# A change to a kernel

A Trainium2 kernel in Tile. Each change is traced through the code before it is run; then its result is given, and at the end why.

## The inputs

From the reference program:

~~~python
D_MODEL = 1024
BATCH = 1
SEQ = 2048
DEPTH = 1
DEC_BATCH = 8
DEC_SEQ = 16
PAST_LEN = 512
CHUNK = 64
Q_BLOCK = 128
EPS = 1e-6
D_SSD = 512
SSD_HEAD_DIM = 64
N_SSD_HEADS = D_SSD // SSD_HEAD_DIM
N_SSD_GROUPS = 2
SSD_HEADS_PER_GROUP = N_SSD_HEADS // N_SSD_GROUPS
D_STATE = 128
SSD_CONV_W = 4
SSD_CONV_DIM = D_SSD + 2 * N_SSD_GROUPS * D_STATE
D_FOX = 512
FOX_HEAD_DIM = 64
N_FOX_HEADS = D_FOX // FOX_HEAD_DIM
FOX_SCALE = FOX_HEAD_DIM ** -0.5
D_MIX = D_SSD + D_FOX
IN_COLS = D_SSD + SSD_CONV_DIM + N_SSD_HEADS + 3 * D_FOX + N_FOX_HEADS
D_FF = 2816
FFN_CONV_W = 3
kernel_name = 'hymba_ssd_fox_convffn_stream_step'
_drawn_inputs = setup_inputs
def setup_inputs(seed: int = 0) -> dict:
    key = jax.random.key(seed)
    ks = jax.random.split(key, 24)
    f32 = jnp.float32
    nrm = lambda k, shape, s=1.0: jax.random.normal(k, shape, f32) * s
    dt0 = jnp.exp(jax.random.uniform(ks[12], (DEPTH, N_SSD_HEADS), f32) * (math.log(0.1) - math.log(0.001)) + math.log(0.001))
    return {
        'x_prompt': nrm(ks[0], (BATCH, SEQ, D_MODEL)),
        'x_sample': nrm(ks[1], (DEC_BATCH, DEC_SEQ, D_MODEL)),
        'cache_fox_k': nrm(ks[2], (DEPTH, DEC_BATCH, PAST_LEN, N_FOX_HEADS, FOX_HEAD_DIM)),
        'cache_fox_v': nrm(ks[3], (DEPTH, DEC_BATCH, PAST_LEN, N_FOX_HEADS, FOX_HEAD_DIM)),
        'cache_fox_logf': jax.nn.log_sigmoid(nrm(ks[4], (DEPTH, DEC_BATCH, PAST_LEN, N_FOX_HEADS)) + 3.0),
        'state_ssd': nrm(ks[5], (DEPTH, DEC_BATCH, N_SSD_HEADS, SSD_HEAD_DIM, D_STATE), 0.5),
        'state_ssd_conv': nrm(ks[6], (DEPTH, DEC_BATCH, SSD_CONV_W - 1, SSD_CONV_DIM)),
        'state_ffn_conv': nrm(ks[7], (DEPTH, DEC_BATCH, FFN_CONV_W - 1, 2 * D_FF)),
        'norm1_g': 1.0 + nrm(ks[8], (DEPTH, D_MODEL), 0.02),
        'w_in': nrm(ks[9], (DEPTH, D_MODEL, IN_COLS), D_MODEL ** -0.5),
        'ssd_conv_w': nrm(ks[10], (DEPTH, SSD_CONV_W, SSD_CONV_DIM), SSD_CONV_W ** -0.5),
        'ssd_conv_b': nrm(ks[11], (DEPTH, SSD_CONV_DIM), 0.02),
        'ssd_dt_bias': dt0 + jnp.log(-jnp.expm1(-dt0)),
        'ssd_a_log': jnp.log(jax.random.uniform(ks[13], (DEPTH, N_SSD_HEADS), f32, 1.0, 16.0)),
        'ssd_d': 1.0 + nrm(ks[14], (DEPTH, N_SSD_HEADS), 0.1),
        'ssd_norm_g': 1.0 + nrm(ks[15], (DEPTH, D_SSD), 0.02),
        'fox_f_bias': jax.random.uniform(ks[16], (DEPTH, N_FOX_HEADS), f32, 1.0, 5.0),
        'w_out': nrm(ks[17], (DEPTH, D_MIX, D_MODEL), D_MIX ** -0.5),
        'norm2_g': 1.0 + nrm(ks[18], (DEPTH, D_MODEL), 0.02),
        'w_up': nrm(ks[19], (DEPTH, D_MODEL, 2 * D_FF), D_MODEL ** -0.5),
        'ffn_conv_w': nrm(ks[20], (DEPTH, FFN_CONV_W, 2 * D_FF), FFN_CONV_W ** -0.5),
        'ffn_conv_b': nrm(ks[21], (DEPTH, 2 * D_FF), 0.02),
        'w_down': nrm(ks[22], (DEPTH, D_FF, D_MODEL), D_FF ** -0.5),
        'final_norm_g': 1.0 + nrm(ks[23], (D_MODEL,), 0.02),
    }
def setup_inputs(seed=0):
    import zlib
    import numpy as np
    out = dict(_drawn_inputs(seed))
    spreads = {}
    factors = {'cache_fox_logf': 8.203,
     'ssd_norm_g': 3.718,
     'norm2_g': 2.874,
     'ffn_conv_b': 4.457,
     'final_norm_g': 8.437}
    for name, (base, spread) in spreads.items():
        noise = np.random.default_rng([zlib.crc32(name.encode()), seed]).standard_normal(out[name].shape)
        drawn = base * np.exp(spread * noise) if base else spread * noise
        out[name] = __import__('jax').numpy.asarray(drawn.astype(out[name].dtype))
    for name, factor in factors.items():
        out[name] = (out[name] * factor).astype(out[name].dtype)
    return out
~~~

## The kernel

This version passes the check below. Parts that the changes do not touch are left out, as marked.

~~~python
from contextlib import ExitStack
import concourse.bass as bass
import concourse.tile as tile
from concourse import mybir
from concourse.masks import make_identity
from concourse._compat import with_exitstack
F32 = mybir.dt.float32
F32R = mybir.dt.float32r
BF16 = mybir.dt.bfloat16
AF = mybir.ActivationFunctionType
ALU = mybir.AluOpType
AX = mybir.AxisListType
PSUM = bass.MemoryType.PSUM
DRAM = bass.MemoryType.DRAM
P = 128
D = 1024
KT = D // P
SEQ = 2048
NB = 8
# ... lines 20 to 22 left out
NTILE = TOK // P
SMP = NTILE - 1
# ... lines 25 to 27 left out
NFF = FF // P
# ... lines 29 to 31 left out
PAD1 = 4
PAD2 = 2
NPART = 4
# ... lines 35 to 40 left out
KB = 4
DQ = "sass"
YB = 9
WB = 6
XB = 1
QB = 4
PB = 5
WA = 3
# ... lines 49 to 54 left out
def hybrid_step(ctx: ExitStack, tc: tile.TileContext, i: dict, o: dict):
    nc = tc.nc
    V, S, G, T = nc.vector, nc.scalar, nc.gpsimd, nc.tensor
    dma, dW, dS, dA = ({"s": nc.sync, "a": nc.scalar, "g": nc.gpsimd}[x].dma_start for x in DQ)
    ctx.enter_context(nc.allow_non_contiguous_dma(reason="small layout moves"))
    dram = ctx.enter_context(tc.tile_pool(name="dram", bufs=1, space=DRAM))
# ... lines 61 to 67 left out
    mix_d = dram.tile([NTILE, P, KT, P], F32, name="mix_d")
# ... lines 69 to 72 left out
    const = ctx.enter_context(tc.tile_pool(name="const", bufs=1))
    ident = const.tile([P, P], F32, name="ident")
# ... lines 75 to 78 left out
    cb = B.enter_context(tc.tile_pool(name="cb", bufs=1, side="right"))
    ones = cb.tile([P, P], F32, name="ones")
    V.memset(ones, 1.0)
    g1c = cb.tile([P, KT], F32, name="g1c")
    nc.scalar.dma_start(g1c, i["g1c"])
    def split(src, hi, lo, heng, leng):
        if heng is S:
            S.copy(hi, src)
        else:
            heng.tensor_copy(hi, src)
        leng.tensor_sub(lo, src, hi.bitcast(F32))
    def split2(src, hi, lo, leng):
        S.copy(hi, src)
        m = src.shape[1] // 2
        for c in (slice(0, m), slice(m, 2 * m)):
            leng.tensor_sub(lo[:, c], src[:, c], hi[:, c].bitcast(F32))
    def rsq(ss, n):
        G.tensor_scalar(ss, ss, 1.0 / n, EPS, op0=ALU.mult, op1=ALU.add)
        G.tensor_tensor(ss, ss, mhalf[:, 0:ss.shape[1]], op=ALU.pow)
# ... lines 98 to 108 left out
    psb = B.enter_context(tc.tile_pool(name="psb", bufs=1, space=PSUM, side="right"))
    ap_ = A.enter_context(tc.tile_pool(name="a", bufs=1, reuse_waits="tile"))
    psa = A.enter_context(tc.tile_pool(name="psa", bufs=1, space=PSUM, reuse_waits="tile"))
    def at(shape, tag, bufs, dt=F32):
        return ap_.tile(shape, dt, tag=tag, name=tag, bufs=bufs)
# ... lines 114 to 117 left out
    def bt_(shape, tag, bufs, dt=F32):
        return bp.tile(shape, dt, tag=tag, name=tag, bufs=bufs)
# ... lines 120 to 125 left out
    def a_head(p):
        first = p == 0
        prev = wins_of[p - 1][-1] if p else None
        wins_of[p] = []
        todo = []
        for e, w in enumerate(part_windows(p)):
            todo.append((e, w, w[0] // P, 2, PAD1, i["xTw"][w[0] // 256]))
            if w[2]:
                todo.append((e, w, SMP, 1, PAD1 + w[1] - w[0], i["xTs"]))
        def load(e, w, c0, n, col, xsrc):
            xTs = []
            for kk in range(0, KT, 4):
                xT = at([P, 4, 256], "qk" if first and e and n == 2 else "xT", 2)
                dma(xT[:, :, :n * P], xsrc[:, kk:kk + 4])
# ... lines 140 to 170 stand in the diff
            N = n * P
            if col == PAD1:
                W = win_width(w, PAD1)
                wt = at([P, 2, KT, W], f"nT{e}", 1, F32R)
                if not e and first:
                    V.memset(wt[:, :, :, 0:PAD1].bitcast(F32), 0.0)
                else:
                    pw, pt = wins_of[p][0] if e else prev
                    ed = PAD1 + pw[1] - pw[0]
                    V.tensor_copy(wt[:, :, :, 0:PAD1], pt[:, :, :, ed - PAD1:ed].bitcast(F32))
                wins_of[p].append((w, wt))
            wt = wins_of[p][e][1]
            pr = tpt()
            for c in range(n):
                T.matmul(pr[:, c * P:(c + 1) * P], ones, dgs[c], start=True, stop=True)
            for kk in range(0, KT, 4):
                xT = xTs[kk // 4]
                for k in range(4):
# ... lines 189 to 209 stand in the diff
        xTs = load(*todo[1])
        dgs = diagonals(ss[2:4])
        yield
        yield from rows(*todo[1], xTs, dgs)
        yield
    def gates(p, dtf):
        n = 5 if p == 0 else 4
        cs = [SMP] if p == 0 else []
        t = at([P, 5, 16], "g_t", 1)
        u = at([P, 5, 16], "g_u", 1)
        s = at([P, 5, 16], "g_s", 1)
        z = at([P, 5, 16], "g_z", 1)
        ac = at([P, 5, 16], "g_a", 1)
        t, u, s, z, ac = (x[:, :n] for x in (t, u, s, z, ac))
        V.tensor_add(t, dtf[:, :n], b16[:, None, :].to_broadcast([P, n, 16]))
# ... lines 225 to 230 stand in the diff
        V.tensor_mul(z, s, s)
# ... lines 232 to 237 stand in the diff
        ld = at([P, 5, 16], "g_ld", 1)[:, :n]
        V.tensor_mul(ld[:, :, 0:8], t[:, :, 0:8], abc[:, None, :].to_broadcast([P, n, 8]))
        V.tensor_scalar_mul(ld[:, :, 8:16], t[:, :, 8:16], -1.0)
        lf = at([P, 5, 8], "g_lf", 1)[:, :n]
        V.tensor_copy(lf, ld[:, :, 8:16])
# ... lines 243 to 248 stand in the diff
        T.matmul(pc[:, 128:192], ones, ld[:, 0:4].rearrange("p c x -> p (c x)"), start=True, stop=True)
        if p == 0:
            T.matmul(pc[:, 64:80], btri, ld[:, 4], start=True, stop=True)
            T.matmul(pc[:, 192:208], blk2, ld[:, 4], start=True, stop=True)
        ct = at([P, 2, 5, 16], "g_ct", 1)[:, :, :n]
        V.tensor_copy(ct, pc[:, 0:256].rearrange("p (a c x) -> p a c x", a=2, x=16)[:, :, :n])
        tp_ = at([P, 5, 8], "g_tp", 1)[:, :n]
        V.tensor_sub(tp_, ct[:, 1, :, 0:8], ct[:, 0, :, 0:8])
        regs = [(slice(0, 4), slice(4 * p, 4 * p + 4))] + ([(slice(4, 5), slice(SMP, SMP + 1))] if p == 0 else [])
        for a, b in regs:
            V.tensor_copy(dt_t[:, b], t[:, a, 0:8])
            V.tensor_copy(acs[:, b], ct[:, 0, a, 0:8])
# ... lines 261 to 266 stand in the diff
        pr = tpt()
        T.transpose(pr[0:8 * n, 0:P], an[:, 0:8 * n], ident)
        ar = at([40, P], "g_ar", 1)
        V.tensor_copy(ar[0:8 * n], pr[0:8 * n, 0:P])
        dS(ac_d[4 * p:4 * p + 4].rearrange("c h p -> (c h) p"), ar[0:32])
        if p == 0:
            dS(ac_d[SMP], ar[32:40])
        nf = at([P, 4, 8], "g_nf", 1)
        for c in range(4):
            V.scalar_tensor_tensor(nf[:, c], ct[:, 0, c, 8:16], -1.0, car, op0=ALU.mult, op1=ALU.subtract)
            V.tensor_add(car, car, ct[:, 1, c, 8:16])
        nh = at([P, 2, 32], "g_nh", 1, F32R)
        split(nf.rearrange("p c h -> p (c h)"), nh[:, 0], nh[:, 1], V, V)
        yield
        for a in range(2):
            pr = tpt()
            for c in range(4):
                T.transpose(pr[0:8, c * P:(c + 1) * P], nh[:, a, c * 8:(c + 1) * 8].bitcast(F32), ident)
# ... lines 285 to 293 left out
        T.matmul(pd[:, 0:64], ones, dm.rearrange("p b h -> p (b h)"), start=True, stop=True)
        S.activation(decs.rearrange("p b h -> p (b h)"), pd[:, 0:64], AF.Exp)
        clf = at([P, 512], "xT", 2)
        dma(clf[:, 0:256], i["clf"])
        pc = tpt()
        T.matmul(pc[:, 0:256], tri, clf[:, 0:256], start=True, stop=True)
        T.matmul(pc[:, 256:512], ones, clf[:, 0:256], start=True, stop=True)
        lcs = pc[:, 0:256].rearrange("p (b c h) -> p b c h", c=4, h=8)
        ltt = pc[:, 256:512].rearrange("p (b c h) -> p b c h", c=4, h=8)
        snf = at([P, 512], "xt", XB)[:, 0:256].rearrange("p (b h c) -> p b h c", h=8, c=4)
# ... lines 304 to 309 left out
        split(snf.rearrange("p b h c -> p (b h c)"), snh[:, 0], snh[:, 1], V, V)
        yield
        pr = tpt()
        for a in range(4):
            T.transpose(pr[:, a * P:(a + 1) * P], snh[:, a // 2, (a % 2) * P:(a % 2 + 1) * P].bitcast(F32), ident)
# ... lines 315 to 321 left out
        V.tensor_reduce(ow, ow8, op=ALU.add, axis=AX.X)
        V.scalar_tensor_tensor(ow, ct[:, 0, 4, 8:16], -1.0, ow, op0=ALU.mult, op1=ALU.subtract)
        owh = at([P, 2, 8], "g_owh", 1, F32R)
        split(ow, owh[:, 0], owh[:, 1], V, V)
        yield
        pr = tpt()
# ... lines 328 to 343 stand in the diff
                    a = PAD1 + (c * P if c != SMP else w[1]) - w[0]
                    for k in range(KT):
                        we = wm[k // 4][:, :, k % 4]
                        T.matmul(ps[:, :n], wt[:, 0, k, a:a + P], we[:, 0, :n], start=k == 0, stop=False)
                        T.matmul(ps[:, :n], wt[:, 0, k, a:a + P], we[:, 1, :n], start=False, stop=False)
                        T.matmul(ps[:, :n], wt[:, 1, k, a:a + P], we[:, 0, :n], start=False, stop=k == KT - 1)
                        if k == KT // 2 - 1:
# ... lines 351 to 356 stand in the diff
                vt = at([P, 256], "ev", 3)
                S.copy(vt, ps[:, 0:256])
                dS(o["v"][c][:, half * 256:(half + 1) * 256], vt)
                if half == 1:
                    V.tensor_copy(dtf[:, 4 if c == SMP else c % 4], ps[:, 256:272])
            return f
        def use_z(half):
            def f(ps, c):
                th = at([P, 256], "ev", 3)
                S.activation(th, ps[:, 0:256], AF.Tanh, scale=0.5)
                zt = at([P, 256], "ev", 3)
# ... lines 368 to 385 stand in the diff
                for k in range(KT):
                    wk = wt[:, :, k, PAD1 - pad:PAD1 - pad + W]
                    T.matmul(ps[:, :W], wc[:, 0, k, :], wk[:, 0], start=k == 0, stop=False)
                    T.matmul(ps[:, :W], wc[:, 0, k, :], wk[:, 1], start=False, stop=False)
                    T.matmul(ps[:, :W], wc[:, 1, k, :], wk[:, 0], start=False, stop=k == KT - 1)
                    if k == KT // 2 - 1:
# ... lines 392 to 397 stand in the diff
            def f(ps, w, W):
                n = w[1] - w[0]
                src = ps[:, 0:n]
                cc = slice(w[0] % 512, w[0] % 512 + n)
                S.activation(sp[:, 0, cc], src, AF.Copy, scale=sc)
                V.scalar_tensor_tensor(sp[:, 1, cc], src, sc, sp[:, 0, cc].bitcast(F32), op0=ALU.mult, op1=ALU.subtract)
                if kind:
                    kf = at([P, 256], "ev", 3)
                    S.copy(kf, src)
                    dS(kT_d[pair, :, w[0]:w[1]], kf)
                if w[2]:
                    st = at([P, 256], "ev", 3)
                    S.activation(st[:, 0:P], ps[:, W - P:W], AF.Copy, scale=sc)
                    dS((o["s_fox_kT"] if kind else qs_d)[pair], st[:, 0:P])
                if w[1] % 512:
                    return
                tt = slice(w[1] - 512, w[1])
                for e in range(2):
                    h = 2 * pair + e
                    hi, lo = (sp[e * 64:(e + 1) * 64, a].bitcast(F32) for a in range(2))
                    dS((k1_d if kind else q1_d)[h, 0, :, tt], hi if kind else lo)
                    dS((k1_d if kind else q1_d)[h, 1, :, tt], lo if kind else hi)
                    dS((k2_d if kind else q2_d)[h, 0:64, tt], hi)
            return f
        def use_x(ct):
            def f(ps, w, W):
                n = w[1] - w[0]
                ac = at([P, 384], "cac", 2)
                th = at([P, 384], "cth", 2)
                off = W - PAD1
                S.activation(ac[:, :off], ps[:, PAD1:W], AF.Identity, scale=cw1[:, ct, 3:4], bias=cw1[:, ct, 4:5])
                for j in range(3):
                    V.scalar_tensor_tensor(ac[:, 0:n], ps[:, 1 + j:1 + j + n], cw1[:, ct, j:j + 1], ac[:, 0:n],
                                           op0=ALU.mult, op1=ALU.add)
                if w[2]:
                    for j in range(3):
                        a = (3 - j) * NB
                        V.scalar_tensor_tensor(ac[:, n + a:off], ps[:, PAD1 + n:W - a], cw1[:, ct, j:j + 1], ac[:, n + a:off],
                                               op0=ALU.mult, op1=ALU.add)
                    V.tensor_add(ac[:, n:n + 24], ac[:, n:n + 24], sc1[:, ct].rearrange("p t b -> p (t b)"))
                S.activation(th[:, :off], ac[:, :off], AF.Tanh)
                V.scalar_tensor_tensor(th[:, :off], th[:, :off], 1.0, ac[:, :off], op0=ALU.add, op1=ALU.mult)
                c0 = w[0] // P
                dS(xb_d[c0:c0 + 2, :, ct, :].rearrange("c p t -> p c t"), th[:, 0:256].rearrange("p (c t) -> p c t", t=P))
                if w[2]:
                    dS(xb_d[SMP, :, ct, :], th[:, 256:384])
                    V.tensor_copy(cs1[:, ct, 3:27], ps[:, W - 24:W])
# ... lines 445 to 459 stand in the diff
    def ssd_chunk(c):
        smp = c == SMP
        xb = bt_([P, 8, P], "xb", 1)
        dma(xb, xb_d[c])
        zt = bt_([P, 512], "zt", 1)
# ... lines 465 to 470 stand in the diff
        pb = pss()
        for g in range(2):
            T.transpose(pb[:, g * P:(g + 1) * P], xb[:, 4 + g], ident)
        for g in range(2):
# ... lines 475 to 478 left out
        S.copy(bt, pb[:, 0:256])
# ... lines 480 to 486 left out
        for k in range(4):
            T.transpose(px[:, k * P:(k + 1) * P], xb[:, k], ident)
# ... lines 489 to 493 left out
        G.tensor_mul(h3(xe), h3(xd), b8(te[:, c]))
        yield
        yield
        py = pss()
        for h in range(8):
            for hf in range(2):
                T.matmul(py[hf * 64:(hf + 1) * 64, h * 64:(h + 1) * 64], sg[:, h, hf * 64:(hf + 1) * 64],
# ... lines 501 to 512 left out
        else:
            for b in range(NB):
                s0 = bt_([P, 512], "k12", KB)
                dma(s0, i["s0T"][b])
# ... lines 517 to 536 left out
        V.scalar_tensor_tensor(yt, yt, 0.5, zt, op0=ALU.mult, op1=ALU.mult)
        yield
        ss = bt_([P, 2], "ss", 2)
# ... lines 540 to 543 left out
        for g in range(2):
            gs = slice(g * 256, (g + 1) * 256)
# ... lines 546 to 554 left out
    def load_k(h, kb):
        k12 = bt_([P, 2, 528], "k12", KB, F32R)
# ... lines 557 to 560 left out
    def load_ks(h, kb):
        ks = bt_([P, 512], "ks", 3, F32R)
# ... lines 563 to 580 left out
    def s_phase(h, qb, done, rest):
# ... lines 582 to 584 left out
        for kb in range(qb + 1):
            ks = load_ks(h, kb)
# ... lines 587 to 614 left out
    late, chores, exps = [], [], []
# ... lines 616 to 620 left out
    def t_phase(h, qb, q12, yl, dn):
# ... lines 622 to 635 left out
        for kb in order:
            kk = load_k(h, kb)
            vr = load_v(h, kb)
            for jj in range(4):
# ... lines 640 to 649 left out
                first = kb == qb and jj == 0
                while len(late) >= (3 if late and late[0][0] == "first" else 2):
                    kind, a, x = late.pop(0)
                    if kind == "first":
                        a.append(psb.tile([P, 512], F32, tag="pv", name="pv", bufs=1))
# ... lines 655 to 657 left out
    def t_rest():
        while late:
            kind, a, x = late.pop(0)
# ... lines 661 to 663 left out
    def attention():
        done, rest = [], []
# ... lines 666 to 673 left out
        for n, (p, h) in enumerate(heads):
# ... lines 675 to 683 left out
            nxt = size[n + 1] if n + 1 < len(heads) else 0
            for _ in t_phase(h, p, done[n], yl, dn):
                k += 1
                if chores:
                    chores.pop(0)()
                while at_s < cum + size[n] + nxt * k // size[n] + LEAD:
                    next(ahead, None)
# ... lines 691 to 693 left out
            while len(done) <= n + 1 < len(heads):
                next(ahead, None)
        t_rest()
    def sample_attention():
        ex = bt_([P, 8, NT], "yt", 1)
        keep = bt_([P, NT], "keep", 1)
        G.affine_select(ex, bh3, pattern=[[-NT, 8], [-1, NT]], compare_op=ALU.is_ge, fill=0.0, base=0, channel_multiplier=1)
# ... lines 701 to 706 left out
        G.affine_select(e3, o3[0:8], pattern=[[-1, 8], [0, NT]], compare_op=ALU.is_equal, fill=0.0, base=0, channel_multiplier=1)
# ... lines 708 to 717 left out
        dma(qTs, qs_d.rearrange("j p t -> p j t"))
        kTs = bt_([P, 4, P], "yt", 1)
        dma(kTs, o["s_fox_kT"].rearrange("j p t -> p j t"))
        qbd = bt_([P, NB, 4, 2 * NT], "q12", QB)
        V.memset(qbd, 0.0)
        for e in range(2):
            rs = slice(e * 64, (e + 1) * 64)
            for j in range(4):
                V.tensor_copy(qbd[rs, :, j, e * NT:(e + 1) * NT], qTs[rs, j].rearrange("p (t b) -> p b t", b=NB))
        for b in range(NB):
            for a in range(2):
                dma(nfb[32 * a:32 * a + 8, 0:PAST].bitcast(F32), sf_d[a, b])
                V.tensor_copy(nfb[32 * a:32 * a + 8, PAST:], nfs[:, a].rearrange("p (t b) -> p b t", b=NB)[:, b])
            kT, vc = [], []
            for a in range(2):
                kt = bt_([P, 2, PAST + NT], "k12", KB)
                dma(kt[:, :, 0:PAST], i["ckT"][b, 2 * a:2 * a + 2].rearrange("j p k -> p j k"))
                V.tensor_copy(kt[:, :, PAST:], kTs.rearrange("p j (t b) -> p j b t", b=NB)[:, 2 * a:2 * a + 2, b])
                kT += [kt[:, 0], kt[:, 1]]
            vn = bt_([NT, 512], "yl", 2)
            dma(vn, o["v"][SMP].rearrange("(t b) d -> b t d", b=NB)[b])
            for a in range(2):
# ... lines 740 to 745 stand in the diff
                for j in range(4):
                    T.matmul(ps[e][32 * j:32 * j + 32, :HW], qbd[:, b, j], kT[j][:, cc], start=True, stop=False,
                             tile_position=(0, 32 * j))
                T.matmul(ps[e][:, :HW], eh, nfb[:, cc], start=False, stop=True)
# ... lines 750 to 756 left out
            for e in range(2):
                S.activation(pr[:, e * HW:(e + 1) * HW], ps[e][:, :HW], AF.Exp, bias=nm[:, 2:3], accum_out=nm[:, 3 + e:4 + e])
# ... lines 759 to 763 left out
            for c in range(4):
                T.transpose(pk[:, c * P:(c + 1) * P], pr[:, c * P:(c + 1) * P], ident)
            pT = bt_([P, 512], "pr", PB)
            S.copy(pT, pk)
            pk = pss()
            T.transpose(pk[0:NT, 0:P], pr[:, PAST:], ident)
# ... lines 770 to 772 left out
            pz = pss()
            for c in range(5):
                for j in range(4):
                    js = slice(j * P, (j + 1) * P)
                    T.matmul(pz[32 * j:32 * j + 32, 0:P], pT[:, c * P + 32 * j:c * P + 32 * j + 32] if c < 4 else pt5[:, 32 * j:32 * j + 32],
                             vc[c][:, js] if c < 4 else vn[:, js], start=c == 0, stop=c == 4, tile_position=(0, 32 * j))
            zs = bt_([P, 64], "zs", 2)
            V.tensor_scalar_mul(zs, pz[:, 0:64], nm[:, 6:7])
            V.scalar_tensor_tensor(zs, pz[:, 64:128], nm[:, 7:8], zs, op0=ALU.mult, op1=ALU.add)
            yield
            pk = pss()
            T.transpose(pk[0:64, 0:P], zs, ident)
            V.tensor_copy(ys.rearrange("p h (t b) -> p h t b", b=NB)[:, :, :, b], pk[0:64, 0:P].rearrange("p (h t) -> p h t", t=NT))
            yield
# ... lines 787 to 793 stand in the diff
            raws[k] = op.tile([P, D], F32, tag="raw", name="raw", bufs=2)
            dma(raws[k], i["w_out"][0, k * P:(k + 1) * P, :])
        load(0)
        load(1)
# ... lines 798 to 815 stand in the diff
        def part(e, k):
            cc = slice(e * 512, (e + 1) * 512)
            T.matmul(ps[e], mx[:, 0, k], wo[k][:, 0, cc], start=k == 0, stop=False)
            T.matmul(ps[e], mx[:, 0, k], wo[k][:, 1, cc], start=False, stop=False)
            T.matmul(ps[e], mx[:, 1, k], wo[k][:, 0, cc], start=False, stop=k == KT - 1)
        with tc.issue_after(after) if after is not None else ExitStack():
            if c >= 12 and c != SMP:
                for k in range(KT):
                    for e in range(2):
                        part(e, k)
            else:
                for e in range(2):
                    for k in range(KT):
# ... lines 829 to 834 stand in the diff
        dS(h_d[c], y)
    ys_ = {}
    nwin = []
    def prep(w, early=False):
        W = win_width(w, PAD2)
        wt = nTp.tile([P, 2, KT, W], F32R, tag="nT", name="nT")
# ... lines 841 to 847 left out
        for c in win_tiles(w):
            col = PAD2 + c * P - w[0] if c != SMP else sb
            nt = tp.tile([P, D], F32, tag="nt", name="nt")
            ss = tp.tile([P, 2], F32, tag="ss", name="ss")
            if early:
                dA(nt, h_d[c])
                for e in range(2):
                    jk = tp.tile([P, 512], F32, tag="ac0", name="ac")
                    S.activation(jk, nt[:, e * 512:(e + 1) * 512], AF.Square, accum_out=ss[:, e:e + 1])
                V.tensor_add(ss[:, 0:1], ss[:, 0:1], ss[:, 1:2])
                src = nt
            else:
                src = yp.tile([P, D], F32, tag="y", name="y")
                dA(src, h_d[c])
                ys_[c] = src
                S.activation(nt, src, AF.Square, accum_out=ss[:, 0:1])
            rsq(ss[:, 0:1], D)
            V.scalar_tensor_tensor(nt, src, ss[:, 0:1], g2B, op0=ALU.mult, op1=ALU.mult)
            for kk in range(2):
                ptt = psm.tile([P, 4, P], F32, tag="mm", name="tp")
                for k in range(4):
                    T.transpose(ptt[:, k, :], nt[:, (4 * kk + k) * P:(4 * kk + k + 1) * P], ident)
                split(ptt, wt[:, 0, 4 * kk:4 * kk + 4, col:col + P], wt[:, 1, 4 * kk:4 * kk + 4, col:col + P], S, V)
        nwin.append((w, wt))
    def load_w(src):
        raw = rp.tile([P, D], F32, tag="raw", name="raw")
        dW(raw, src)
        wr = bp3.tile([P, 2, D], F32R, tag="w", name="wr", bufs=WB)
        split(raw, wr[:, 0], wr[:, 1], S, G)
        return wr
    def up(f, wg, ht, base, w, wt):
# ... lines 879 to 882 left out
        for e in range(2):
            ct = f + e * NFF
            ps = psm.tile([P, 512], F32, tag="mm", name="mm")
            wc = wg[e].rearrange("p a (k c) -> p a k c", c=P)
            mm3(ps, lambda k: wc[:, 0, k, :], lambda k: wc[:, 1, k, :], wt, W, KT)
            ac = tp.tile([P, 512], F32, tag=f"ac{e}", name="ac")
            S.activation(ac[:, :off], ps[:, PAD2:W], AF.Identity, scale=cw2[:, ct, 2:3], bias=cw2[:, ct, 3:4])
            for j in range(2):
                V.scalar_tensor_tensor(ac[:, 0:n], ps[:, j:j + n], cw2[:, ct, j:j + 1], ac[:, 0:n], op0=ALU.mult, op1=ALU.add)
# ... lines 892 to 915 left out
    def finish(c):
        y = ys_.pop(c)
        nt = tp.tile([P, D], F32, tag="nt", name="nt")
        ss = tp.tile([P, 2], F32, tag="ss", name="ss")
        S.activation(nt, y, AF.Square, accum_out=ss[:, 0:1])
# ... lines 921 to 925 left out
    def ffn_part(x):
        part = FPARTS[x]
        tiles = [c for w in part for c in win_tiles(w)]
# ... lines 929 to 969 left out
    G.affine_select(tri, ones, pattern=[[1, P]], compare_op=ALU.is_ge, fill=0.0, base=0, channel_multiplier=-1)
# ... lines 971 to 976 left out
    G.affine_select(btri, blk2, pattern=[[1, P]], compare_op=ALU.is_ge, fill=0.0, base=0, channel_multiplier=-1)
    o3 = ones.rearrange("p (b t) -> p b t", t=NT)
    bh3 = cb.tile([P, 8, NT], F32, name="bh3")
    G.affine_select(bh3, o3, pattern=[[-NT, 8], [0, NT]], compare_op=ALU.is_ge, fill=0.0, base=0, channel_multiplier=1)
    G.affine_select(bh3, bh3, pattern=[[NT, 8], [0, NT]], compare_op=ALU.is_ge, fill=0.0, base=NT - 1, channel_multiplier=-1)
    identb = cb.tile([P, P], BF16, name="identb")
    V.tensor_copy(identb, ident)
    maskT = cb.tile([P, P], BF16, name="maskT")
    V.memset(maskT, 0.0)
    G.affine_select(maskT, maskT, pattern=[[-1, P]], compare_op=ALU.is_ge, fill=NEG, base=0, channel_multiplier=1)
    cw1 = cb.tile([P, 8, 5], F32, name="cw1")
    dma(cw1, i["cw1"])
    V.tensor_scalar_mul(cw1, cw1, 0.5)
    b16 = cb.tile([P, 16], F32, name="b16")
    dma(b16[:, 0:8], i["ssd_dt_bias"][0:1, :].to_broadcast([P, 8]))
    dma(b16[:, 8:16], i["fox_f_bias"][0:1, :].to_broadcast([P, 8]))
    abc = cb.tile([P, 8], F32, name="abc")
    dma(abc, i["ssd_a_log"][0:1, :].to_broadcast([P, 8]))
    S.activation(abc, abc, AF.Exp)
    V.tensor_scalar_mul(abc, abc, -1.0)
    dbc = cb.tile([P, 8], F32, name="dbc")
    dma(dbc, i["ssd_d"][0:1, :].to_broadcast([P, 8]))
    ngB = cb.tile([P, 512], F32, name="ngB")
    dma(ngB, i["ssd_norm_g"][0:1, :].to_broadcast([P, 512]))
# ... lines 1001 to 1013 left out
    s1 = at([P, 512], "xt", XB)[:, 0:192].rearrange("p (k t b) -> p k t b", k=8, b=NB)
    dma(s1, i["st1"])
# ... lines 1016 to 1024 left out
    def constant_rows():
# ... lines 1026 to 1028 left out
        for row, v in ((q2_d[:, 64:66], 0), (q2_d[:, 66:68], 1), (k2_d[:, 66:68], 0)):
            for c in range(4):
                dma(row.rearrange("h r k -> r h k")[:, :, c * 512:(c + 1) * 512], cst[:, v:v + 1].to_broadcast([2, H, 512]))
    def chain(*gs):
        for g in gs:
            yield from g
    def chunks(*cs):
        return chain(*(ssd_chunk(c) for c in cs))
    def part_steps(p):
        body = bodies[p]
        hd = a_head(p + 1) if p + 1 < NPART else None
# ... lines 1040 to 1046 stand in the diff
            return
        next(hd)
        yield ("wait", 1)
        next(hd)
        yield ("wait", 3)
        next(hd)
        yield ("wait", 1)
        next(hd)
        bodies.append(a_body(p + 1))
        for c in bodies[p + 1]:
            if c is None:
                return
            yield c
    def out_steps():
# ... lines 1061 to 1068 stand in the diff
        nonlocal tp, op, pso
        tp = F.enter_context(tc.tile_pool(name="t3", bufs=2, reuse_waits="tile"))
# ... lines 1071 to 1085 stand in the diff
        n = hold = 0
        stage, credit = 0, 0.0
        gen = part_steps(0)
        side, given, total, cnt, side_p = None, 0, 0, 0, -1
        for u in att:
            if u is None:
                credit += 3.0
            else:
                if u != side_p:
                    for _ in side or ():
                        pass
                    side_p = u
                    f, total = sides[u]
# ... lines 1099 to 1101 left out
                while given < total * cnt // (32 * (u + 1)):
                    next(side, None)
                    given += 1
                if hold:
                    hold -= 1
                    continue
                if gen is not None:
                    start = fill[stage - 1][2] if stage else 0
# ... lines 1110 to 1115 stand in the diff
                elif isinstance(c, tuple):
                    hold = c[1]
                else:
                    credit -= c
        for _ in side:
            pass
        if gen is not None:
            for _ in gen:
                pass
    B.close()
    one = F.enter_context(tc.tile_pool(name="o3", bufs=1, side="right", reuse_waits="tile"))
    g2B = one.tile([P, D], F32, name="g2B")
    dA(g2B, i["norm2_g"][0:1, :].to_broadcast([P, D]))
    yp = F.enter_context(tc.tile_pool(name="y3", bufs=YB, side="right", reuse_waits="tile"))
    nTp = F.enter_context(tc.tile_pool(name="nT2", bufs=2, side="right", reuse_waits="tile"))
    psm = F.enter_context(tc.tile_pool(name="psm3", bufs=5, space=PSUM, side="right", reuse_waits="tile"))
    for w, cs in zip(FPARTS[0], ((11, 12, 13), (14, 15))):
        prep(w, True)
        for c in cs:
            for _ in out_proj(c, None if c >= 12 else pv_ins[-1]):
                pass
    gfB = one.tile([P, D], F32, name="gfB")
    dA(gfB, i["final_norm_g"].rearrange("(a d) -> a d", a=1).to_broadcast([P, D]))
    cw2 = one.tile([P, 2 * NFF, 4], F32, name="cw2")
    dA(cw2, i["cw2"])
    s2 = tp.tile([P, 2 * NFF, 2, NB], F32, tag="nt", name="s2")
    dA(s2, i["st2"])
# ... lines 1143 to 1151 left out
    rp = F.enter_context(tc.tile_pool(name="r3", bufs=3, reuse_waits="tile"))
# ... lines 1153 to 1157 left out
def _lay_in(x):
    import numpy as np
    x = {k: np.asarray(v) for k, v in x.items()}
    def tiles_cm(w):
        n = w.shape[1] // P
        return w.reshape(KT, P, n, P).transpose(2, 1, 0, 3)
    def tiles_tm(w):
        return w.reshape(KT, P, w.shape[1]).transpose(1, 0, 2)
    w = x["w_in"][0]
    xs = x["x_sample"].transpose(1, 0, 2).reshape(P, D)
    xp = x["x_prompt"][0]
    a = {
        "xr": np.concatenate([xp, xs]).reshape(NTILE, P, D),
        "xTw": xp.reshape(8, 256, KT, P).transpose(0, 3, 2, 1),
        "xTs": xs.reshape(P, KT, P).transpose(2, 1, 0),
        "w_cm": np.concatenate([tiles_cm(w[:, C_Q:C_K]), tiles_cm(w[:, C_K:C_V]), tiles_cm(w[:, C_X:C_DT])]).reshape(16, P, D),
        "w_tm0": tiles_tm(np.concatenate([w[:, C_V + 256:C_F], w[:, C_DT:C_Q], w[:, C_F:]], axis=1)),
        "w_tm": np.stack([tiles_tm(w[:, c:c + 256]) for c in (C_V, C_Z, C_Z + 256)]),
# ... lines 1176 to 1226 left out
~~~

## The check

Each version is built for the chip and then run in the instruction-level simulator with its race detector on. The run must end, and the outputs must be finite and agree with the reference within bounds. A version can fail by a data race, a semaphore race, a deadlock, NaN or inf, wrong values, a read of memory that it has not written, or a refusal by the build. The simulator fills memory that was never written with NaN and refuses most reads of bytes that still belong to an earlier tile. Tile gives a tile its slot at its first write; tiles of one tag take their slots in the order in which the code first writes them, while other ready work may be reordered; a deadlock over slots is found when the kernel is built.

## Change 1, to the kernel above

~~~diff
--- before.py
+++ after.py
@@ -140,31 +140,30 @@
                 xTs.append(xT)
             return xTs
         def sizes_by_columns(n, xTs):
-            sq = at([P, 2, 4, 256], "cmw", WA)
+            sq = []
             for kk in range(2):
-                S.activation(sq[:, kk, :, :n * P], xTs[kk][:, :, :n * P], AF.Square)
+                sq.append(bt_([P, 4 * 264], "k12", KB)[:, 0:D].rearrange("p (k t) -> p k t", k=4))
+                S.activation(sq[kk][:, :, :n * P], xTs[kk][:, :, :n * P], AF.Square)
             pz = tpt()
             for c in range(n):
                 for k in range(KT):
-                    T.matmul(pz[:, c:c + 1], sq[:, k // 4, k % 4, c * P:(c + 1) * P], ones[:, 0:1], start=k == 0, stop=k == KT - 1)
+                    T.matmul(pz[:, c:c + 1], sq[k // 4][:, k % 4, c * P:(c + 1) * P], ones[:, 0:1], start=k == 0, stop=k == KT - 1)
             ss = at([P, 2], "ss", 4)
             V.tensor_scalar(ss[:, 0:n], pz[:, 0:n], 1.0 / D, EPS, op0=ALU.mult, op1=ALU.add)
             G.tensor_tensor(ss[:, 0:n], ss[:, 0:n], mhalf[:, 0:n], op=ALU.pow)
             return [ss[:, c:c + 1] for c in range(n)]
-        def sizes(c):
-            ss = at([P, 2], "ss", 4)
-            for hf in range(2):
-                xt = at([P, 512], "xt", XB)
-                dA(xt, i["xr"][c][:, hf * 512:(hf + 1) * 512])
-                S.activation(xt, xt, AF.Square, accum_out=ss[:, hf:hf + 1])
-            V.tensor_add(ss[:, 0:1], ss[:, 0:1], ss[:, 1:2])
-            rsq(ss[:, 0:1], D)
-            return ss[:, 0:1]
+        def half_row(n):
+            xt = at([P, 512], "xt", XB)
+            dma(xt, i["xr"][todo[0][2] + n // 2][:, n % 2 * 512:(n % 2 + 1) * 512])
+            return xt
         def diagonals(ss):
             dgs = []
             for x in ss:
                 dg = at([P, P], "dg", 2)
-                S.activation(dg, ident, AF.Identity, scale=x)
+                if first:
+                    V.tensor_scalar_mul(dg, ident, x)
+                else:
+                    S.activation(dg, ident, AF.Identity, scale=x)
                 dgs.append(dg)
             return dgs
         def rows(e, w, c0, n, col, xsrc, xTs, dgs):
@@ -189,21 +188,41 @@
                     V.scalar_tensor_tensor(xT[:, k, :N], xT[:, k, :N], g1c[:, kk + k:kk + k + 1], pr[:, :N],
                                            op0=ALU.mult, op1=ALU.mult)
                 split(xT[:, :, :N], wt[:, 0, kk:kk + 4, col:col + N], wt[:, 1, kk:kk + 4, col:col + N], S,
-                      V if kk else G)
+                      V if kk or first else G)
                 if not kk:
                     yield
         if first:
             for t in todo:
                 xTs = load(*t)
-                dgs = diagonals(sizes_by_columns(t[3], xTs))
+                if t is todo[0]:
+                    wload()
+                    wload()
+                ss = sizes_by_columns(t[3], xTs)
+                if t is todo[0]:
+                    wsplit()
+                dgs = diagonals(ss)
                 yield
                 for _ in rows(*t, xTs, dgs):
                     pass
+                if t is todo[0]:
+                    wsplit()
                 yield
             return
         xTs = load(*todo[0])
-        ss = [sizes(todo[0][2] + c) for c in range(4)]
-        yield
+        xt = half_row(0)
+        yield
+        ss = []
+        for n in range(8):
+            if n % 2 == 0:
+                x = at([P, 2], "ss", 4)
+            S.activation(xt, xt, AF.Square, accum_out=x[:, n % 2:n % 2 + 1])
+            if n < 7:
+                xt = half_row(n + 1)
+            if n % 2:
+                V.tensor_add(x[:, 0:1], x[:, 0:1], x[:, 1:2])
+                rsq(x[:, 0:1], D)
+                ss.append(x[:, 0:1])
+            yield
         dgs = diagonals(ss[0:2])
         yield
         yield from rows(*todo[0], xTs, dgs)
@@ -225,6 +244,7 @@
         V.tensor_scalar_mul(t[:, :, 8:16], t[:, :, 8:16], -1.0)
         S.activation(u, t, AF.Abs)
         S.activation(u, u, AF.Exp, scale=-1.0)
+        yield
         V.tensor_scalar_add(s, u, 2.0)
         V.reciprocal(s, s)
         V.tensor_mul(s, s, u)
@@ -232,6 +252,7 @@
         V.tensor_scalar_mul(ac, z, 1.0 / 17)
         for m in (15, 13, 11, 9, 7, 5, 3):
             V.scalar_tensor_tensor(ac, ac, 1.0 / m, z, op0=ALU.add, op1=ALU.mult)
+        yield
         V.scalar_tensor_tensor(ac, ac, 1.0, s, op0=ALU.add, op1=ALU.mult)
         V.tensor_scalar_max(t, t, 0.0)
         V.scalar_tensor_tensor(t, ac, 2.0, t, op0=ALU.mult, op1=ALU.add)
@@ -243,6 +264,7 @@
         dS(o["logf"][:, 4 * p:4 * p + 4], lf[:, 0:4])
         if p == 0:
             dS(o["logf"][:, SMP], lf[:, 4])
+        yield
         yield
         pc = tpt()
         T.matmul(pc[:, 0:64], tri, ld[:, 0:4].rearrange("p c x -> p (c x)"), start=True, stop=True)
@@ -261,6 +283,7 @@
             S.activation(te[:, b], tp_[:, a], AF.Exp)
             S.activation(ea[:, b], ct[:, 0, a, 0:8], AF.Exp)
         S.activation(dec[:, 4 * p:4 * p + 4], ct[:, 1, 0:4, 0:8], AF.Exp)
+        yield
         yield
         an = at([P, 40], "g_an", 1)
         V.tensor_copy(an[:, 0:8 * n].rearrange("p (c h) -> p c h", h=8), ct[:, 0, :, 0:8])
@@ -328,16 +351,48 @@
         for a in range(2):
             T.transpose(pr[0:8, a * P:(a + 1) * P], owh[:, a].bitcast(F32), ident)
         V.tensor_copy(nfs, pr[0:8, 0:256].rearrange("p (a t) -> p a t", a=2))
+    def queue_of_weights():
+        q = []
+        for p in range(NPART):
+            for x in ("v1", 0, "v0", 4, 1, 5, 2, 6, 3, 7, 8, "z0", 9, "z1", 10, 11, 12, 13, 14, 15):
+                if isinstance(x, int):
+                    q.append((i["w_cm"][x], None))
+                else:
+                    src, n = {"v1": (i["w_tm0"], 272), "v0": (i["w_tm"][0], 256), "z0": (i["w_tm"][1], 256),
+                              "z1": (i["w_tm"][2], 256)}[x]
+                    q += [(src[:, 4 * e:4 * e + 4], n) for e in range(2)]
+        return q
+    wq, raws, tiles, used = queue_of_weights(), [], [], [0]
+    def wload():
+        src, n = wq[len(raws)]
+        raw = at([P, 4 * 272], "craw", 2)
+        raw = raw[:, 0:D].rearrange("p (k c) -> p k c", c=P) if n is None else raw[:, 0:4 * n].rearrange("p (k c) -> p k c", c=n)
+        dma(raw, src.rearrange("p (k c) -> p k c", c=P) if n is None else src)
+        raws.append(raw)
+    def wsplit():
+        j = len(tiles)
+        n = wq[j][1]
+        if n is None:
+            we = at([P, 2, KT, P], "cmw", WA, F32R)
+        else:
+            we = at([P, 2, 4, n], "cmw", WA, F32R)
+        split2(raws[j], we[:, 0], we[:, 1], G)
+        tiles.append(we)
+    def pump():
+        if len(tiles) < len(raws) and len(tiles) - used[0] < WA:
+            wsplit()
+        while len(raws) < len(wq) and len(raws) - len(tiles) < 2:
+            wload()
+    def need(n):
+        while len(tiles) < used[0] + n:
+            if len(raws) == len(tiles):
+                wload()
+            wsplit()
+        return tiles[used[0]:used[0] + n]
     def a_body(p):
         wins = wins_of[p]
-        def proj_tm(src, n, use):
-            wm = []
-            for e in range(2):
-                raw = at([P, 4, 272], "craw", 2)
-                dW(raw[:, :, :n], src[:, 4 * e:4 * e + 4])
-                we = at([P, 2, 4, 272], "cmw", WA, F32R)
-                split2(raw[:, :, :n], we[:, 0, :, :n], we[:, 1, :, :n], G)
-                wm.append(we)
+        def proj_tm(n, use):
+            wm = need(2)
             for w, wt in wins:
                 for c in win_tiles(w):
                     ps = mmt()
@@ -351,6 +406,7 @@
                             yield 1.45
                     use(ps, c)
                     yield 1.45
+            used[0] += 2
         dtf = at([P, 5, 16], "dtf", 1)
         def use_v(half):
             def f(ps, c):
@@ -368,18 +424,8 @@
                 V.scalar_tensor_tensor(zt, th, 1.0, ps[:, 0:256], op0=ALU.add, op1=ALU.mult)
                 dS(z_d[c][:, half * 256:(half + 1) * 256], zt)
             return f
-        yield from proj_tm(i["w_tm0"], 272, use_v(1))
-        gs = gates(p, dtf)
-        next(gs)
-        yield from proj_tm(i["w_tm"][0], 256, use_v(0))
-        def load_cm(ct):
-            raw = at([P, 4 * 272], "craw", 2)
-            dW(raw[:, 0:D], i["w_cm"][ct])
-            wc = at([P, 2, KT, P], "cmw", WA, F32R)
-            split2(raw[:, 0:D].rearrange("p (k c) -> p k c", c=P), wc[:, 0], wc[:, 1], G)
-            return wc
-        def proj_cm(ct, use, pad):
-            wc = load_cm(ct)
+        def proj_cm(use, pad):
+            wc, = need(1)
             for w, wt in wins:
                 W = win_width(w, PAD1) - PAD1 + pad
                 ps = mmt()
@@ -392,6 +438,7 @@
                         yield W * 0.0055
                 use(ps, w, W)
                 yield W * 0.0055
+            used[0] += 1
         def use_qk(kind, pair):
             sc = 0.125 if kind == 0 else 1.0
             sp = at([P, 2, 512], "qk", 2, F32R)
@@ -445,15 +492,27 @@
                 if w[1] == SEQ:
                     V.tensor_copy(cs1[:, ct, 0:3], ps[:, W - 3:W])
             return f
-        for pair in range(4):
-            for ct, kind in ((pair, 0), (4 + pair, 1)):
-                next(gs, None)
-                yield from proj_cm(ct, use_qk(kind, pair), 0)
+        yield from proj_tm(272, use_v(1))
+        gs = gates(p, dtf)
+        def rest():
+            yield from proj_cm(use_qk(0, 0), 0)
+            yield from proj_tm(256, use_v(0))
+            yield from proj_cm(use_qk(1, 0), 0)
+            for pair in range(1, 4):
+                yield from proj_cm(use_qk(0, pair), 0)
+                yield from proj_cm(use_qk(1, pair), 0)
+        for c in rest():
+            next(gs, None)
+            yield c
+        for _ in gs:
+            pass
         yield None
-        for ct in range(8):
-            yield from proj_cm(8 + ct, use_x(ct), PAD1)
-        yield from proj_tm(i["w_tm"][1], 256, use_z(0))
-        yield from proj_tm(i["w_tm"][2], 256, use_z(1))
+        yield from proj_cm(use_x(0), PAD1)
+        yield from proj_tm(256, use_z(0))
+        yield from proj_cm(use_x(1), PAD1)
+        yield from proj_tm(256, use_z(1))
+        for ct in range(2, 8):
+            yield from proj_cm(use_x(ct), PAD1)
         if p == NPART - 1:
             dS(o["conv1"], cs1)
         yield None
@@ -465,6 +524,8 @@
         dma(zt, z_d[c])
         sg = bt_([P, 8, P], "sg", 1)
         dma(sg.rearrange("p h l -> p (h l)"), ac_d[c:c + 1].rearrange("c h p -> c (h p)").to_broadcast([P, D]))
+        yield
+        yield
         for h in range(8):
             S.activation(sg[:, h], sg[:, h], AF.Relu, scale=-1.0, bias=acs[:, c, h:h + 1])
         S.activation(sg, sg, AF.Exp, scale=-1.0)
@@ -740,6 +801,7 @@
                 vt = bt_([P, 2, 528], "k12", KB)
                 dma(vt[:, :, 0:512], i["cv"][b, a * 256:(a + 1) * 256].rearrange("(c p) d -> p c d", p=P))
                 vc += [vt[:, 0], vt[:, 1]]
+            yield
             ps = [pss(), pss()]
             for e in range(2):
                 cc = slice(e * HW, (e + 1) * HW)
@@ -787,7 +849,7 @@
         for h in range(H):
             dS(mix_d[SMP, (h % 2) * 64:(h % 2 + 1) * 64, 4 + h // 2, :], ys[:, h])
     tp = op = pso = None
-    wo = []
+    wo, ready = [], []
     def out_weights():
         raws = {}
         def load(k):
@@ -798,18 +860,26 @@
         yield ("wait", 3)
         for k in range(KT):
             w = op.tile([P, 2, D], F32R, tag="wo", name="wo", bufs=KT)
-            with tc.issue_after(exps[-1]):
-                split2(raws[k], w[:, 0], w[:, 1], G)
+            split(raws[k], w[:, 0], w[:, 1], G, G)
             wo.append(w)
             if k + 2 < KT:
                 load(k + 2)
             yield ("wait", 2)
-    def out_proj(c, after=None):
+    def out_rows(c):
         mr = op.tile([P, KT, P], F32, tag="raw", name="raw", bufs=2)
+        parts = [slice(0, KT - 1), slice(KT - 1, KT)] if 12 <= c < 16 else [slice(0, KT)]
+        for ks in parts:
+            dA(mr[:, ks], mix_d[c][:, ks])
+        yield
         mx = op.tile([P, 2, KT, P], F32R, tag="mx", name="mx", bufs=2)
-        for ks in ([slice(0, KT - 1), slice(KT - 1, KT)] if 12 <= c < 16 else [slice(0, KT)]):
-            dA(mr[:, ks], mix_d[c][:, ks])
+        for ks in parts:
             split(mr[:, ks], mx[:, 0, ks], mx[:, 1, ks], S, V)
+        yield mx
+    def out_proj(c, after=None, mx=None, nxt=None):
+        if mx is None:
+            g = out_rows(c)
+            next(g)
+            mx = next(g)
         y = op.tile([P, D], F32, tag="y", name="y", bufs=1)
         dA(y, i["xr"][c])
         ps = [pso.tile([P, 512], F32, tag="dn", name="dn") for _ in range(2)]
@@ -829,6 +899,8 @@
                         part(e, k)
                         if k % 2:
                             yield 1.36
+                        if e and k == 4 and nxt is not None:
+                            ready.append(next(nxt))
         for e in range(2):
             cc = slice(e * 512, (e + 1) * 512)
             V.tensor_add(y[:, cc], y[:, cc], ps[e])
@@ -1040,7 +1112,7 @@
         for k, c in enumerate(body):
             if c is None:
                 break
-            if k in (12, 40) and hd:
+            if hd and (k >= 8 and k % 2 == 0 and k <= 24 or k == 40):
                 next(hd)
             yield c
         if not hd:
@@ -1061,8 +1133,17 @@
         A.close()
         open_out()
         yield from out_weights()
-        for c in [SMP] + list(range(11)):
-            yield from out_proj(c)
+        cs = [SMP] + list(range(11))
+        g = out_rows(cs[0])
+        next(g)
+        yield ("wait", 3)
+        mx = next(g)
+        for n, c in enumerate(cs):
+            g = out_rows(cs[n + 1]) if n + 1 < len(cs) else None
+            if g:
+                next(g)
+            yield from out_proj(c, None, mx, g)
+            mx = ready.pop() if g else None
     F = ExitStack()
     O = ExitStack()
     def open_out():
@@ -1071,15 +1152,16 @@
         op = O.enter_context(tc.tile_pool(name="op", bufs=1, reuse_waits="tile"))
         pso = O.enter_context(tc.tile_pool(name="pso", bufs=3, space=PSUM, reuse_waits="tile"))
     fill = [(0, 157.0, 20), (1, 140.0, 80), (2, 140.0, 172), (3, 69.0, 216), (4, 132.0, 318)]
-    sides = {0: (sample_attention, 5 * NB + 1), 1: (lambda: chunks(SMP, 0, 1, 2), 49), 2: (lambda: chunks(3, 4, 5, 6, 7), 51),
-             3: (lambda: chunks(*range(8, 16)), 81)}
-    with tc.manual_schedule(engines={nc.tensor.engine}):
+    sides = {0: (sample_attention, 6 * NB + 1), 1: (lambda: chunks(SMP, 0, 1), 45), 2: (lambda: chunks(2, 3, 4, 5, 6), 61),
+             3: (lambda: chunks(*range(7, 16)), 109)}
+    with tc.manual_schedule(engines={e.engine for e in (T, V, S, G)}):
         bodies = [a_body(0)]
         for k, c in enumerate(bodies[0]):
             if c is None:
                 break
             if k < 4:
                 next(head0)
+            pump()
             if k == 12:
                 constant_rows()
         att = attention()
@@ -1110,6 +1192,8 @@
                     credit += fill[stage][1] / (fill[stage][2] - start)
             while gen is not None and credit > 0 and not hold:
                 c = next(gen, None)
+                if stage < 4:
+                    pump()
                 if c is None:
                     stage += 1
                     gen = (part_steps(stage) if stage < NPART else out_steps()) if stage < len(fill) else None
~~~

### Trace

1. Inventory, in the order of the diff.
- `sizes_by_columns`: `sq` leaves tag `cmw` for two `k12` tiles. `sizes` becomes `half_row` (tag `xt`, one slot). `diagonals` uses `V` when `first`.
- `rows`: the low half goes to `V` when `first`. The first head calls `wload` and `wsplit`. Later heads yield once per half row.
- `gates`: four more yields.
- Weight queue: `wq`, `raws`, `tiles`, `used`, with `craw` (2) and `cmw` (3). `proj_tm` and `proj_cm` take tiles from `need`.
- `a_body`: the projections are reordered.
- `ssd_chunk`: two yields. `sample_attention`: one yield before the score matmuls.
- `out_weights`: `split(..., G, G)`. `out_rows` is prefetched from inside `out_proj`.
- `part_steps`: `next(hd)` at k = 8, 10, ..., 24 and 40. `sides` is regrouped. `manual_schedule` covers T, V, S and G. `pump()` is called in both loops.

2. Does `sq` fit, and who writes it? `4 * 264` is 1056 words, the size of the `[P, 2, 528]` tiles of `k12`. The view `[:, 0:D]` is 4 × 256. Each activation writes `:n * P`, and the matmul reads columns up to `n * P` of the same tile. Only the first head takes this path; six tiles pass through four slots, and each is last read by matmuls emitted before the next pair is written.

3. Does the queue deliver the matrix each user expects? Queue: v1 (2 tiles), 0, v0 (2), 4, 1, 5, 2, 6, 3, 7, 8, z0, 9, z1, 10..15. Users: `proj_tm(272, use_v(1))`, q pair 0 (row 0), `use_v(0)`, k pair 0 (row 4), then 1, 5, 2, 6, 3, 7, then `use_x(0)` (row 8), z0, row 9, z1, rows 10 to 15. They agree trip for trip. `w_tm0` has 256 + 8 + 8 = 272 columns, matching n. `split2` halves 8 into 4 and 4 for cm and 4 into 2 and 2 for tm.

4. Can a `cmw` tile be overwritten or awaited in a cycle?
- At the start the head makes tiles 0 and 1, and `need(2)` returns them. `pump` sees 2 - 0 < 3 and makes tile 2; then 3 - 0 stops it.
- After v1, `used[0] += 2` comes after the last matmul is emitted, so tile 3 takes a slot whose readers all precede it.
- A middle trip: `used` 2, row 0 is tile 2, and tiles 3 and 4 may be ahead, making three.
- `craw`: the guard `len(raws) - len(tiles) < 2` means raw j + 2 follows split j.
- At the end, `if stage < 4` stops `pump` before `A.close()` runs inside stage 4. All 4 × 24 entries are consumed by then.

5. Head yields. For p > 0: one after `half_row(0)`, eight in the loop, one after `dgs`, one in `rows`, one after the second `dgs`, one in `rows`, one last: 14. Calls: nine at k = 8..24, one at 40, four afterwards: 14, so no StopIteration. Does k reach 40? Two windows give 8 × 2 × 2 = 32 for x and 2 × 4 × 2 = 16 for z, 48 in all. The tenth call stops after `dgs`, so the write to `nT0`, which has one slot, comes only after the body has finished reading the old window.

6. Tag `xt`: `half_row(n + 1)` follows the activation that last touches the previous tile. `gates` takes `xt` (`snf`) only in the sample part, before head 1 starts. Tag `ss` holds four tiles for four live ones. All columns of `x` are written before `V.tensor_add` reads them.

7. Gates. `next(gs, None)` first runs after all of v1 is emitted, so `dtf` is written. `for _ in gs: pass` finishes the gates before `yield None`, so `nfs`, `ac_d` and `dt_t` exist before attention.

8. The new yield in `sample_attention`: four `k12` tiles are allocated and unread when it yields. Attention's `load_k` uses the same four slots. Could T sit at an attention matmul whose tile waits for a slot that later sample matmuls hold?
- Part 0 has 32 units, 8 heads × 4. The side does `49 * cnt // 32` steps, six per batch row, if the +1 is the tail after the loop.
- Head n loads its key between units 4n and 4n + 1. At cnt = 4n the side has done floor(6.125 n) = 6, 12, ..., 42 steps, a whole number of rows, so all four tiles' readers are already emitted.
- The bad state, step 1 mod 6, stands after cnt = 1, 5, 9 and 13. The next unit there is jj = 1 of the same head, which loads nothing.
- If `cnt` rises only after the side loop (that line is left out), the counts at a load are 4, 10, ..., again not 1 mod 6.

9. The converse: the head's `kk` plus four sample tiles make five for four slots, so the last `vt` waits. It can take a slot of `kt`, freed by the score matmuls of step 2, which do not need `vt`. At cnt = 19 the side is at step 29, where `pz` needs `vt` before the head's last jj; step 26 has freed `kt` by then. Tile takes slots from a free pool, so there is no cycle. The waiting DMA is on sync, which is not in the manual set, so ready weight loads can pass it.

10. Regrouped sides. Chunk yields rise from 10 to 12: 5 × 12 + 1 = 61, 9 × 12 + 1 = 109, SMP 20 + 24 + 1 = 45. Inputs: chunks 2 to 6 run after unit 96 while part 1 ends near 80; chunk 12 begins near unit 262 and part 3 ends near 216. Readers: chunk 10 is emitted at about 48 of 109 steps, near unit 248, and `out_rows(10)` is reached only later. `mix_d` is written before it is read.

11. `out_rows`: `mx` has two slots. `next(nxt)` at e = 1, k = 4 creates the next while the current is read, and the one before it is fully emitted. c = SMP and 0..10 all take the else branch, so `ready.pop()` always has an entry. `mr` shares `raw` with two slots, and the previous one is split already. `y` follows the previous store to `h_d`.

12. `split(..., G, G)`: both tiles are SBUF, which GpSimd may reach. The Trainium skill's GPSIMD page warns that consecutive Pool instructions do not order its cores; here the partitions match, and Tile tracks the dependency.

13. Fixed order on V, S and G: a cycle needs a tile written before an earlier same-tag tile's last access when slots are spent. The printed `dg`, `ev`, `cac`, `qk`, `xT` and PSUM uses keep lifetimes nested. The lines of `t_phase`, `s_phase` and the tag `pr` are left out, so that remainder cannot be closed.

14. Weighing. No fault is found on printed lines. The riskiest new access is the `k12` hold over the new yield, closed by `6 * NB + 1` in `sides` against 32 units. The remaining doubt is a slot deadlock in hidden lines under the manual order. The forecast is a pass.

Verdict before the run: it passes the check (chance of passing: 73 in 100).

### Result

The version passed the check. It also gave the right result on a Trainium2 chip.

## Why change 1 passed

A near version deadlocked:

~~~text
DeadlockException: Deadlock detected!
Tile xT_719 (needed by I-720, InstDMACopy from kernel.py::319) is waiting for a slot of tag 'xT' (without tag= or offset=, a tile's tag is its name) of pool 'a' (bufs=2); all of that tag's slots are held by xT_325, xT_327.
Tile cmw_329 (needed by I-330, InstActivation from kernel.py::145) is waiting for a slot of tag 'cmw' (without tag= or offset=, a tile's tag is its name) of pool 'a' (bufs=3); all of that tag's slots are held by cmw_134, cmw_159, cmw_306.
[cut]
~~~

From that version to this one:

~~~diff
--- before.py
+++ after.py
@@ -141,11 +141,12 @@
             return xTs
         def sizes_by_columns(n, xTs):
-            sq = at([P, 2, 4, 256], "cmw", WA)
+            sq = []
             for kk in range(2):
-                S.activation(sq[:, kk, :, :n * P], xTs[kk][:, :, :n * P], AF.Square)
+                sq.append(bt_([P, 4 * 264], "k12", KB)[:, 0:D].rearrange("p (k t) -> p k t", k=4))
+                S.activation(sq[kk][:, :, :n * P], xTs[kk][:, :, :n * P], AF.Square)
             pz = tpt()
             for c in range(n):
                 for k in range(KT):
-                    T.matmul(pz[:, c:c + 1], sq[:, k // 4, k % 4, c * P:(c + 1) * P], ones[:, 0:1], start=k == 0, stop=k == KT - 1)
+                    T.matmul(pz[:, c:c + 1], sq[k // 4][:, k % 4, c * P:(c + 1) * P], ones[:, 0:1], start=k == 0, stop=k == KT - 1)
             ss = at([P, 2], "ss", 4)
             V.tensor_scalar(ss[:, 0:n], pz[:, 0:n], 1.0 / D, EPS, op0=ALU.mult, op1=ALU.add)
~~~

The place most likely to break was tag `cmw` (`WA = 3`) while `head0` is still running between body steps. `wsplit()` runs twice in the first head; later `pump()` splits a third weight tile because `len(tiles) - used[0] < WA`. The first two tiles are read by the v1 matmuls over every window of `wins` and the third only by the trip after them, so none of the three slots frees before v1 reaches the sample tile.

The near version also put `sq` in `cmw`. Its message shows `cmw_329`, needed by the Square activation I-330, waiting on `cmw_134, cmw_159, cmw_306` (likely the two head tiles and the pumped one). The v1 matmuls still need columns of `wt` that the head has not yet written (the sample tile's, since the second window's own pair takes tag `qk` and not `xT`); those columns need the scales from `sq`; `sq` needs a weight's slot. `xT_719` waits on `xT_325, xT_327`, likely the tiles that blocked Square should read.

The passing line is `bt_([P, 4 * 264], "k12", KB)`: four slots, which attention and the sample rows use only later. The earlier kernel kept `sq` in `cmw` safely, since `proj_tm` split two weight tiles and no pump took the third slot.

The deciding rule, from the message: a tile waits while all of its tag's slots are held by other tiles, here until a holder's last reader.

The trace in hindsight. Steps 2 and 4 decided it: step 2 moved `sq` to `k12`, and step 4 counted three weight tiles ("tiles 3 and 4 may be ahead, making three"). Neither joins them: three weights fill `cmw`, so `sq` there would have closed a cycle with the `wt` columns that v1 still waits for. Recounted: 24 tiles a part, 14 head yields, 61, 109 and 45 side steps, all agree. The pass settles step 13's doubt about the manual order on V, S and G, and the `k12` sharing of steps 8 and 9 for this schedule. Steps 8 to 10 rested on left-out sample, chunk and loop lines; step 9 also assumed the free pool behaviour.

To carry over. When weights are prefetched up to a tag's full `bufs`, check that no other tile of that tag is needed to produce the data those weights wait to multiply.
